# A two-layer conditioned trunk of gated FFNs and a gated mixer

A Trainium2 kernel in raw Bass, and a series of changes to it. Each change is traced through the code, then its result is given.

Each layer runs an FFN, a mixer and a second FFN, and each of these blocks starts with an RMS norm whose scale and shift come from modulation blocks that the GpSimd queue loads and the Vector engine sums. The SP queue streams weight chunks through a ring of four slots; the Scalar engine copies each chunk to `w_hi`, the Vector engine puts the remainder into `w_lo`, and PE adds three products per tile into PSUM. Semaphores order every hand-over: `raw_landed`, `hi_ready`, `lo_ready` and `chunk_used` for the ring, `gate_free` and `up_free` for the FFN banks, `ada_summed` and `ada_landed` for the modulation blocks. Many buffers share SBUF bytes: setup inputs, FFN activations, mixer operands and the final output are declared in blocks that give their space back. The same semaphore chains must therefore also order accesses to different buffers at the same address.

## The inputs

The reference program's inputs, by name, type and shape:

~~~text
x: float32 [1, 256, 1024]
c: float32 [1, 1024]
w_in: float32 [2, 1024, 8192]
gmlp_ws: float32 [2, 8, 128, 128]
gmlp_b: float32 [2, 8, 128]
hgrn_lb_logits: float32 [2, 1024]
w_branch_a: float32 [2, 1024, 1024]
w_branch_b: float32 [2, 1024, 1024]
w_out: float32 [2, 1024, 1024]
ffn_w13: float32 [2, 2, 1024, 5632]
ffn_w2: float32 [2, 2, 2816, 1024]
norm_w: float32 [2, 3, 1024]
ada_w: float32 [2, 1024, 9216]
ada_b: float32 [2, 9216]
final_norm_w: float32 [1024]
~~~

## The kernel

This version passes the check below. Parts that the changes do not touch are left out, as marked.

~~~python
from contextlib import ExitStack
import numpy as np
import concourse.bass as bass
from concourse import mybir
F32 = mybir.dt.float32
F32R = mybir.dt.float32r
U8 = mybir.dt.uint8
ALU = mybir.AluOpType
ACT = mybir.ActivationFunctionType
P = 128
DEPTH = 2
D = 1024
T = 256
KT = D // P
NT = T // P
HID = 2816
HT = HID // P
EPS = 1e-6
HEADS = 8
N_ADA = 9
RING = 4
CHUNK = 1024
KC = 4
JC = 256
PAIRS = HID // JC
ADA_BLOCKS = N_ADA * D // 256
FFN_CHUNKS = 4 * PAIRS + HT
SEGMENTS = (3, 2, 1, 0, 4, 5, 6, 7)
GROUPS = 16
MIX_CHUNKS = 4 * GROUPS + 3 * 8
LAYER_CHUNKS = 2 * FFN_CHUNKS + MIX_CHUNKS
ALL_CHUNKS = DEPTH * LAYER_CHUNKS
FFN_JOBS = 2 * PAIRS
PROJ_JOBS = 2 * GROUPS
MIX_JOBS = PROJ_JOBS + 12
LAYER_JOBS = 2 * FFN_JOBS + MIX_JOBS
LEVELS = (1, 2, 4, 8, 16, 32, 64)
MIX_READS = 2 + 4 * (1 + len(LEVELS)) + 4 + 2
ADA_PLAN = {0: (8, 11, 2, 3), 1: (36, 11, 2, 1), 2: (58, 11, 0, 3), 3: (72, 0, 0, 0)}
ADA_MIX = (32, 4)
ROW_C, ROW_LB, ROW_NW, ROW_FN, ROWS = 0, 8, 24, 72, 80
def trunk(nc, x, c, w_in, gmlp_ws, gmlp_b, lb_logits, w_a, w_b, w_o, w13, w2, norm_w, ada_w, ada_b,
          final_w, ident_in, level_mask_in, tril_in, out):
    ctx = ExitStack()
    with ctx:
        def sb(name, shape, dt=F32, stack=ctx):
            return stack.enter_context(nc.sbuf_tensor(name, shape, dt))
        def sem(name):
            return ctx.enter_context(nc.semaphore(name))
        raw = sb("raw", [P, RING, CHUNK])
        w_hi = sb("w_hi", [P, RING, CHUNK], F32R)
        w_lo = sb("w_lo", [P, RING, CHUNK], F32R)
        ada_raw = sb("ada_raw", [P, 2, KT, 256])
        ada_acc = sb("ada_acc", [P, 2, 256])
# ... lines 55 to 68 left out
        tril = sb("tril", [P, P])
        level_mask = sb("level_mask", [P, len(LEVELS), P], U8)
        lb_t = sb("lb_t", [P, 6, HEADS])
        bias_row = sb("bias_row", [1, HEADS, P])
        ln_stats = sb("ln_stats", [P, 16, 6])
        ln_mv = sb("ln_mv", [P, 16, 2])
        ln_rstd = sb("ln_rstd", [P, 16])
        ws_t = sb("ws_t", [P, HEADS, P])
        with ExitStack() as tmp:
            silu_a = sb("silu_a", [P, 2, 512], F32, tmp)
            gated = sb("gated", [P, 2, 512], F32, tmp)
        norm_tmp = sb("norm_tmp", [P, KT, T])
        with ExitStack() as tmp:
            g_hi = sb("g_hi", [P, HT, T], F32R, tmp)
            g_lo = sb("g_lo", [P, HT, T], F32R, tmp)
        def unit(name, dt=F32, stack=ctx):
            return sb(name, [P, KT, T], dt, stack)
        with ExitStack() as tmp:
            rows_in = sb("rows_in", [P, 3, P], F32, tmp)
            x_in = sb("x_in", [P, NT, D], F32, tmp)
            mask_in = sb("mask_in", [P, len(LEVELS), P], F32, tmp)
            y_out = sb("y_out", [P, NT, D], F32, tmp)
            y_t = sb("y_t", [P, KT, T], F32, tmp)
        with ExitStack() as tmp:
            yb_hi = unit("yb_hi", F32R, tmp)
            yb_lo = unit("yb_lo", F32R, tmp)
        key = unit("key")
        query = unit("query")
        logf = unit("logf")
        pair = unit("pair")
        decay = unit("decay")
        score = unit("score")
        val = unit("val")
        with ExitStack() as tmp:
            v_gate = unit("v_gate", F32, tmp)
        ya_hi = unit("ya_hi", F32R)
        u_gate = unit("u_gate")
        ya_lo = unit("ya_lo", F32R)
        ga = unit("ga")
# ... lines 108 to 110 left out
        bank = [ctx.enter_context(nc.psum_tensor(f"bank{i}", [P, 512], F32)) for i in range(8)]
        raw_landed = [sem(f"raw_landed{i}") for i in range(RING)]
        hi_ready, lo_ready, chunk_used = (sem(n) for n in ("hi_ready", "lo_ready", "chunk_used"))
        gate_free, up_free = sem("gate_free"), sem("up_free")
        g_hi_ready, g_lo_ready = sem("g_hi_ready"), sem("g_lo_ready")
        proj_taken, branch_taken = sem("proj_taken"), sem("branch_taken")
        small_landed, x_landed, const_landed = sem("small_landed"), sem("x_landed"), sem("const_landed")
        ws_landed, bias_landed = sem("ws_landed"), sem("bias_landed")
        ones_ready, consts_ready, setup_v = sem("ones_ready"), sem("consts_ready"), sem("setup_v")
        rows_turned, params_ready, c_ready = sem("rows_turned"), sem("params_ready"), sem("c_ready")
        x_turned, h_loaded = sem("x_turned"), sem("h_loaded")
        ada_landed = [sem("ada_landed0"), sem("ada_landed1")]
        ada_summed, ada_reduced, mod_ready = sem("ada_summed"), sem("ada_reduced"), sem("mod_ready")
        h_ready, sq_ready, sum_ready, rms_ready = sem("h_ready"), sem("sq_ready"), sem("sum_ready"), sem("rms_ready")
        t_ready, x_hi_ready, x_lo_ready, vv = sem("t_ready"), sem("x_hi_ready"), sem("x_lo_ready"), sem("vv")
# ... lines 126 to 136 left out
        def ffn_chunk0(f):
            return (f // 2) * LAYER_CHUNKS + (f % 2) * (FFN_CHUNKS + MIX_CHUNKS)
        def ffn_job0(f):
            return (f // 2) * LAYER_JOBS + (f % 2) * (FFN_JOBS + MIX_JOBS)
        def mix_chunk0(l):
            return l * LAYER_CHUNKS + FFN_CHUNKS
        def mix_job0(l):
            return l * LAYER_JOBS + FFN_JOBS
        def job_bank(j):
            return bank[4 + j % 4]
        norm_bank = {0: bank[2], 1: bank[7], 2: bank[0], 3: bank[7], 4: bank[7], 5: bank[0], 6: bank[7]}
        def halves(t, m):
            flat = t[:, :, :].rearrange("p h t -> p (h t)")
            return flat.rearrange("p (b two m) -> p b two m", two=2, m=m)
        block = ctx.enter_context(nc.Block())
        w13_v = w13.rearrange("l w (q k p) c -> l w q p k c", k=KC, p=P)
        w2_v = w2.rearrange("l w (k p) c -> l w p k c", p=P)
        in_v = w_in.rearrange("l (q k p) c -> l q p k c", k=KC, p=P)
        mix_v = [w.rearrange("l (q k p) c -> l q p k c", k=KC, p=P) for w in (w_a, w_b, w_o)]
        @block.sync
        def _(sp):
            def load(slot, src, wait):
                if wait is not None:
                    sp.wait_ge(lo_ready, wait)
                dst = raw[:, slot, :]
                if len(src.shape) == 3:
                    dst = dst.rearrange("p (k c) -> p k c", k=KC)
                sp.dma_start(dst, src).then_inc(raw_landed[slot], 16)
            def ffn(f):
                l, w, c0 = f // 2, f % 2, ffn_chunk0(f)
                def pair_loads(p, first):
                    for i in range(4):
                        col = p * JC + (i // 2) * HID
                        load((c0 + i) % RING, w13_v[l, w, i % 2][:, :, bass.ds(col, JC)],
                             None if first else c0 + 4 * p + i - RING + 1)
                if f == 0:
                    pair_loads(0, True)
                    with sp.Fori(1, PAIRS) as p:
                        pair_loads(p, False)
                else:
                    with sp.Fori(0, PAIRS) as p:
                        pair_loads(p, False)
                d0 = c0 + 4 * PAIRS
                with sp.Fori(0, HT // 4) as t:
                    for i in range(4):
                        load((d0 + i) % RING, w2_v[l, w][:, bass.ds(4 * t + i, 1), :].rearrange("p k c -> p (k c)"),
                             d0 + 4 * t + i - RING + 1)
                for k in range(HT // 4 * 4, HT):
                    load((d0 + k) % RING, w2_v[l, w][:, k, :], d0 + k - RING + 1)
            def mixer(l):
                c0 = mix_chunk0(l)
                for half in range(2):
                    with sp.Fori(0, 4) as s:
                        first = s * D + 4 * D if half else s * -D + 3 * D
                        for i in range(8):
                            at = c0 + 32 * half + i
                            load(at % RING, in_v[l, i % 2][:, :, bass.ds(first + (i // 2) * JC, JC)],
                                 at + 8 * s - RING + 1)
                for b in range(3):
                    for i in range(8):
                        at = c0 + 64 + 8 * b + i
                        load(at % RING, mix_v[b][l, i % 2][:, :, (i // 2) * JC:(i // 2 + 1) * JC], at - RING + 1)
            for l in range(DEPTH):
                ffn(2 * l)
                mixer(l)
                ffn(2 * l + 1)
            for n in range(NT):
                sp.wait_ge(y_copied, 4 * (n + 1))
                sp.dma_start(out[0, n * P:(n + 1) * P, :], y_out[:, n, :]).then_inc(y_stored, 16)
            sp.wait_ge(y_stored, 16 * NT)
        ada_v = ada_w.rearrange("l (k p) c -> l p k c", p=P)
        @block.gpsimd
        def _(pool):
            def ada_load(n, blk, parity, wait=True):
                if wait:
                    pool.wait_ge(ada_summed, KT * n - KT)
                l, b = blk
                pool.dma_start(ada_raw[:, parity, :, :], ada_v[l][:, :, bass.ds(b * 256, 256)]).then_inc(ada_landed[parity], 16)
            def ws_load(l):
                if l:
                    pool.wait_ge(mix_read, MIX_READS * l)
                    pool.wait_ge(mix_scored, MIX_READS * l)
                pool.dma_start(ws_raw[:, :, :], gmlp_ws[l].rearrange("g t s -> t g s")).then_inc(ws_landed, 16)
                pool.dma_start(bias_row[:, :, :], gmlp_b[l:l + 1]).then_inc(bias_landed, 16)
            for n in range(8):
                ada_load(n, (0, n), n % 2, n >= 2)
            ws_load(0)
            def ada_phase(f):
                n0, in_w13, per_loop, rest = ADA_PLAN[f]
                l, b0 = n0 // ADA_BLOCKS, n0 % ADA_BLOCKS
                if not in_w13:
                    return
                count = in_w13 + 5 * per_loop + rest
                with pool.Fori(0, count // 2) as t:
                    for i in range(2):
                        ada_load(n0 + 2 * t + i, (l, b0 + 2 * t + i), i)
                if count % 2:
                    ada_load(n0 + count - 1, (l, b0 + count - 1), (count - 1) % 2)
            ada_phase(0)
            for n in range(ADA_MIX[0], ADA_MIX[0] + ADA_MIX[1]):
                ada_load(n, (0, n), n % 2)
            ada_phase(1)
            ws_load(1)
            ada_phase(2)
        @block.scalar
        def _(act):
            nxt = [0]
            def split(chunk, slot, wait_slot=True):
                act.wait_ge(raw_landed[slot], 16 * (chunk // RING + 1))
                if wait_slot:
                    act.wait_ge(chunk_used, chunk - RING + 1)
                nc.scalar.activation(w_hi[:, slot, :], raw[:, slot, :], ACT.Copy).then_inc(hi_ready, 1)
            def split_at(base, step, i):
                c = base + i
                slot = c % RING
                act.wait_ge(raw_landed[slot], 16 * (c // RING + 1) + 16 * step)
                act.wait_ge(chunk_used, c - RING + 1 + RING * step)
                nc.scalar.activation(w_hi[:, slot, :], raw[:, slot, :], ACT.Copy).then_inc(hi_ready, 1)
            def advance(n):
                for _ in range(n):
                    if nxt[0] < ALL_CHUNKS:
                        split(nxt[0], nxt[0] % RING, nxt[0] >= RING)
                        nxt[0] += 1
            act.dma_start(rows_in[ROW_C:ROW_C + 8, 0, :], c.rearrange("o (k p) -> (o k) p", p=P)).then_inc(small_landed, 16)
            act.dma_start(rows_in[ROW_LB:ROW_NW, 0, :], lb_logits.rearrange("l (k p) -> (l k) p", p=P)).then_inc(small_landed, 16)
            act.dma_start(rows_in[ROW_NW:ROW_FN, 0, :], norm_w.rearrange("l s (k p) -> (l s k) p", p=P)).then_inc(small_landed, 16)
            act.dma_start(rows_in[ROW_FN:ROWS, 0, :], final_w.rearrange("(k p) -> k p", p=P)).then_inc(small_landed, 16)
            act.dma_start(rows_in[0:72, 1:3, :], ada_b.rearrange("l (k p) -> k l p", p=P)).then_inc(small_landed, 16)
            act.dma_start(ident[:, :], ident_in).then_inc(small_landed, 16)
            act.dma_start(x_in[:, :, :], x[0].rearrange("(n p) d -> p n d", p=P)).then_inc(x_landed, 16)
            act.dma_start(tril[:, :], tril_in).then_inc(const_landed, 16)
            act.dma_start(mask_in[:, :, :], level_mask_in).then_inc(const_landed, 16)
            act.sem_inc(gate_free, 2)
            act.wait_ge(params_ready, 2)
            nc.scalar.activation(c_act[:, :], params[:, ROW_C:ROW_C + KT], ACT.Silu).then_inc(c_ready, 1)
            act.wait_ge(softmax_v, 1)
            nc.scalar.activation(lb_t[:, 2:4, :], lb_t[:, 0:2, :], ACT.Exp).then_inc(softmax_a, 1)
            act.wait_ge(softmax_v, 2)
            nc.scalar.activation(lb_t[:, 5, :], lb_t[:, 4, :], ACT.Ln).then_inc(softmax_a, 1)
            for q in range(4):
                act.wait_ge(x_turned, q + 1)
                nc.scalar.activation(h[:, 2 * q:2 * q + 2, :].rearrange("p k t -> p (k t)"), bank[4 + q][:, :], ACT.Copy).then_inc(h_ready, 2)
            advance(4)
            def norm(n):
                for m in range(KT):
                    act.wait_ge(h_ready, KT * n + m + 1)
                    nc.scalar.activation(norm_tmp[:, m, :], h[:, m, :], ACT.Square).then_inc(sq_ready, 1)
                act.wait_ge(sum_ready, n + 1)
                nc.scalar.activation(rstd[:, :], norm_bank[n][:, 0:T], ACT.Sqrt, bias=eps_t[:, 0:1], scale=1.0 / D).then_inc(rms_ready, 1)
                if n == 3 * DEPTH:
                    return
                shift = (3 * n) * KT
                for m in range(KT):
                    act.wait_ge(t_ready, KT * n + m + 1)
                    nc.scalar.activation(x_hi[:, m, :], norm_tmp[:, m, :], ACT.Identity, bias=mod[:, shift + m:shift + m + 1]).then_inc(x_hi_ready, 1)
            def ffn(f):
                c0, j0 = ffn_chunk0(f), ffn_job0(f)
                n_split = nxt[0]
                def gate(p, parity):
                    act.wait_ge(chunk_used, c0 + 4 * p + 2)
                    act.wait_ge(up_free, PAIRS * f + p + 1)
                    nc.scalar.activation(silu_a[:, parity, :], job_bank(j0 + 2 * parity)[:, :], ACT.Silu).then_inc(gate_free, 1)
                    act.wait_ge(up_free, PAIRS * f + p + 3)
                    dst = g_hi[:, bass.ds(2 * p, 2), :] if not isinstance(p, int) else g_hi[:, 2 * p:2 * p + 2, :]
                    nc.scalar.activation(dst.rearrange("p k t -> p (k t)"), gated[:, parity, :], ACT.Copy).then_inc(g_hi_ready, 1)
                with act.Fori(0, PAIRS // 2) as t:
# ... lines 303 to 316 left out
            def mixer(l):
                c0, j0 = mix_chunk0(l), mix_job0(l)
                def take(g, fn, dst, token_major=False, **kw):
                    for j in (2 * g, 2 * g + 1):
                        act.wait_ge(chunk_used, c0 + 2 * j + 2)
                        src, q = job_bank(j0 + j), j % 4
                        if token_major:
                            d = dst[:, :, :].rearrange("p k t -> p (k t)").rearrange("p (n d) -> p n d", n=NT)[:, :, q * JC:(q + 1) * JC]
                            s = src[:, :].rearrange("p (n d) -> p n d", n=NT)
                        else:
                            d = dst[:, 2 * q:2 * q + 2, :].rearrange("p k t -> p (k t)")
                            s = src[:, :]
                        nc.scalar.activation(d, s, fn, **kw).then_inc(proj_taken, 1)
                def level(n, m):
                    act.wait_ge(suffix_ready, 8 * l + n + 1)
                    d, pre = halves(decay, m), halves(logf, m)
                    nc.scalar.activation(d[:, :, 0, :], d[:, :, 0, :], ACT.Exp).then_inc(decay_ready, 1)
                    nc.scalar.activation(d[:, :, 1, :], pre[:, :, 1, :], ACT.Exp).then_inc(decay_ready, 1)
                steps = 3 if l == 0 else 6
                fa = [steps * 0 + (0 if l == 0 else 4)]
                fv = [l]
                def f_step(out_, in_, fn, wait_self=True, **kw):
                    if wait_self:
                        act.wait_ge(f_act, fa[0])
                    nc.scalar.activation(out_, in_, fn, **kw).then_inc(f_act, 1)
                    fa[0] += 1
# ... lines 343 to 394 left out
                for b in range(4):
                    act.wait_ge(o_done, 4 * l + b + 1)
                    nc.scalar.activation(o_t[:, 2 * b:2 * b + 2, :].rearrange("p k t -> p (k t)"), bank[b][:, :], ACT.Copy)
                    nc.scalar.activation(sq_o[:, 2 * b:2 * b + 2, :].rearrange("p k t -> p (k t)"), bank[b][:, :], ACT.Square).then_inc(o_taken, 1)
                advance(4)
                take(14, ACT.Sigmoid, gb)
                for b in range(4):
                    act.wait_ge(o_summed, 4 * l + b + 1)
                    r = rms_o[:, 2 * b:2 * b + 2, :].rearrange("p k t -> p (k t)")
                    nc.scalar.activation(r, bank[b][:, :], ACT.Ln, bias=eps_t[:, 0:1], scale=1.0 / P).then_inc(aa, 1)
                act.wait_ge(aa, 4 * (l + 1))
                rl = rms_o[:, :, :].rearrange("p k t -> p (k t)")
                nc.scalar.activation(rl, rl, ACT.Exp, scale=-0.5).then_inc(o_rms, 1)
                advance(4)
                take(15, ACT.Sigmoid, gb)
                advance(4)
                act.wait_ge(yb_full, l + 1)
                nc.scalar.activation(yb_hi[:, :, :].rearrange("p k t -> p (k t)"), o_t[:, :, :].rearrange("p k t -> p (k t)"), ACT.Copy).then_inc(yb_hi_ready, 1)
                advance(8)
                for b in range(4):
                    act.wait_ge(m_full, 4 * l + b + 1)
                    nc.scalar.activation(ya_hi[:, 2 * b:2 * b + 2, :].rearrange("p k t -> p (k t)"), ga[:, 2 * b:2 * b + 2, :].rearrange("p k t -> p (k t)"), ACT.Copy).then_inc(m_hi_ready, 1)
                    if b < 2:
                        advance(2)
                advance(8)
            for l in range(DEPTH):
                norm(3 * l)
                ffn(2 * l)
                norm(3 * l + 1)
                mixer(l)
                norm(3 * l + 2)
                ffn(2 * l + 1)
            norm(3 * DEPTH)
            for q in range(8):
                act.wait_ge(y_turned, q + 1)
                nc.scalar.activation(y_out[:, q // 4, (q % 4) * 256:(q % 4 + 1) * 256], bank[q][:, 0:256], ACT.Copy).then_inc(y_copied, 1)
        @block.vector
        def _(dve):
            nxt = [0]
            def low(c, slot, value):
                dve.wait_ge(hi_ready, value)
                nc.vector.tensor_tensor(w_lo[:, slot, :], raw[:, slot, :], w_hi[:, slot, :], ALU.subtract).then_inc(lo_ready, 1)
            def advance(n):
                for _ in range(n):
                    if nxt[0] < ALL_CHUNKS:
                        low(nxt[0], nxt[0] % RING, nxt[0] + 1)
                        nxt[0] += 1
            def flat(t):
                return t[:, :, :].rearrange("p k t -> p (k t)")
            chain = [0]
            def link(ins):
                chain[0] += 1
                ins.then_inc(vv, 1)
                dve.wait_ge(vv, chain[0])
            def ada_part(n, parity, acc, k):
                wk = ada_raw[:, parity, k, :]
                if k == 0:
                    last = nc.vector.tensor_scalar(acc, wk, c_act[:, 0:1], None, ALU.mult)
                else:
                    dve.wait_ge(ada_summed, KT * n + k)
                    last = nc.vector.scalar_tensor_tensor(out=acc, in0=wk, scalar=c_act[:, k:k + 1], in1=acc, op0=ALU.mult, op1=ALU.add)
                last.then_inc(ada_summed, 1)
            def ada_block(n, acc):
                dve.wait_ge(ada_landed[n % 2], 16 * (n // 2 + 1))
                for k in range(KT):
                    ada_part(n, n % 2, acc, k)
            nc.vector.memset(ones[:, :], 1.0).then_inc(ones_ready, 1)
            nc.vector.memset(eps_t[:, 0:1], EPS).then_inc(consts_ready, 1)
            nc.vector.memset(eps_t[:, 1:2], 1.0).then_inc(consts_ready, 1)
            dve.sem_inc(up_free, 2)
            dve.wait_ge(rows_turned, 1)
            nc.vector.tensor_copy(params[:, :], bank[1][:, 0:ROWS]).then_inc(params_ready, 1)
            nc.vector.tensor_copy(adab[:, :], bank[1][:, 128:128 + 144]).then_inc(params_ready, 1)
            dve.wait_ge(params_ready, 2)
            l0, l1 = params[:, ROW_LB:ROW_LB + 8], params[:, ROW_LB + 8:ROW_LB + 16]
            link(nc.vector.tensor_tensor(lb_t[:, 4, :], l0, l1, ALU.max))
            link(nc.vector.tensor_tensor(lb_t[:, 0, :], l0, lb_t[:, 4, :], ALU.subtract))
            nc.vector.tensor_tensor(lb_t[:, 1, :], l1, lb_t[:, 4, :], ALU.subtract).then_inc(softmax_v, 1)
            dve.wait_ge(softmax_a, 1)
            nc.vector.tensor_tensor(lb_t[:, 4, :], lb_t[:, 2, :], lb_t[:, 3, :], ALU.add).then_inc(softmax_v, 1)
            dve.wait_ge(softmax_a, 2)
            link(nc.vector.reciprocal(lb_t[:, 3, :], lb_t[:, 4, :]))
            link(nc.vector.tensor_tensor(lb_t[:, 0, :], lb_t[:, 0, :], lb_t[:, 5, :], ALU.subtract))
            link(nc.vector.tensor_tensor(lb_t[:, 1, :], lb_t[:, 1, :], lb_t[:, 5, :], ALU.subtract))
            link(nc.vector.tensor_tensor(lb_t[:, 2, :], lb_t[:, 2, :], lb_t[:, 3, :], ALU.mult))
            dve.wait_ge(const_landed, 32)
            nc.vector.tensor_copy(level_mask[:, :, :], mask_in[:, :, :])
            dve.wait_ge(c_ready, 1)
            for n in range(8):
                if n >= 2:
                    dve.wait_ge(ada_reduced, n - 1)
                ada_block(n, ada_acc[:, n % 2, :])
            dve.wait_ge(ada_reduced, 8)
            nc.vector.tensor_tensor(mod[:, 0:16], bank[0][:, 0:16], adab[:, 0:16], ALU.add).then_inc(mod_ready, 1)
            advance(4)
            mods = [1]
            def norm(n):
                final = n == 3 * DEPTH
                g = (3 * n) * KT
                if not final:
                    l, s = n // 3, n % 3
                    dve.wait_ge(mod_ready, mods[0])
                    nw = params[:, ROW_NW + 8 * n:ROW_NW + 8 * n + 8]
                    link(nc.vector.scalar_tensor_tensor(out=scale_a[:, :], in0=mod[:, g + KT:g + 2 * KT], scalar=1.0, in1=nw, op0=ALU.add, op1=ALU.mult))
                    scale = scale_a[:, :]
                else:
                    scale = params[:, ROW_FN:ROW_FN + 8]
                dve.wait_ge(rms_ready, n + 1)
                link(nc.vector.reciprocal(rstd[:, :], rstd[:, :]))
                def low_x(m):
                    dve.wait_ge(x_hi_ready, KT * n + m + 1)
                    nc.vector.scalar_tensor_tensor(out=x_lo[:, m, :], in0=norm_tmp[:, m, :], scalar=mod[:, g + m:g + m + 1], in1=x_hi[:, m, :], op0=ALU.add, op1=ALU.subtract).then_inc(x_lo_ready, 1)
                for m in range(KT):
                    dst = y_t if final else norm_tmp
                    nc.vector.scalar_tensor_tensor(out=dst[:, m, :], in0=h[:, m, :], scalar=scale[:, m:m + 1], in1=rstd[:, :], op0=ALU.mult, op1=ALU.mult).then_inc(y_ready if final else t_ready, 1)
                    if not final and m >= 2:
                        low_x(m - 2)
                if not final:
                    low_x(KT - 2)
                    low_x(KT - 1)
            def residual(n, factor, tile):
                g = (3 * (n - 1) + 2) * KT
                link(nc.vector.tensor_scalar(coef[:, :], mod[:, g:g + KT], 1.0, factor, ALU.add, ALU.mult))
                for m in range(KT):
                    src = tile(m)
                    nc.vector.scalar_tensor_tensor(out=h[:, m, :], in0=src, scalar=coef[:, m:m + 1], in1=h[:, m, :], op0=ALU.mult, op1=ALU.add).then_inc(h_ready, 1)
            def ffn(f):
# ... lines 522 to 524 left out
                def up(p, parity):
                    dve.wait_ge(gate_free, PAIRS * f + p + 3)
                    dve.wait_ge(chunk_used, f0 + 4 * p + 4)
                    nc.vector.tensor_tensor(gated[:, parity, :], silu_a[:, parity, :], job_bank(j0 + 2 * parity + 1)[:, :], ALU.mult).then_inc(up_free, 1)
                    dve.wait_ge(g_hi_ready, PAIRS * f + p + 1)
                    k = slice(2 * p, 2 * p + 2) if isinstance(p, int) else bass.ds(2 * p, 2)
                    nc.vector.tensor_tensor(g_lo[:, k, :].rearrange("p k t -> p (k t)"), gated[:, parity, :], g_hi[:, k, :].rearrange("p k t -> p (k t)"), ALU.subtract).then_inc(g_lo_ready, 1)
                def ada_step(n, landed, parity, ks):
                    if ks[0] == 0:
                        dve.wait_ge(ada_landed[parity], landed)
                        dve.wait_ge(ada_reduced, n - 1)
                    for k in ks:
                        ada_part(n, parity, ada_acc[:, parity, :], k)
                def landed_count(n):
                    return 16 * (n // 2 + 1)
                with dve.Fori(0, PAIRS // 2) as t:
                    for parity in range(2):
                        for i in range(4):
                            if in_w13:
                                ada_step(n0 + 2 * t + parity, landed_count(n0 + parity) + 16 * t, parity, (2 * i, 2 * i + 1))
                            low(None, (c0 + i) % RING, c0 + 4 * parity + i + 1 + 8 * t)
                        up(2 * t + parity, parity)
                nxt[0] += 8 * (PAIRS // 2)
                if in_w13:
                    n = n0 + PAIRS - 1
                    for i in range(4):
                        ada_step(n, landed_count(n), 0, (2 * i, 2 * i + 1))
                        advance(1)
                else:
                    advance(4)
                up(PAIRS - 1, 0)
# ... lines 556 to 563 left out
                with dve.Fori(0, left // 4) as t:
                    for i in range(4):
                        if per_loop:
                            par = (n1 + i // 2) % 2
                            ada_step(n1 + 2 * t + i // 2, landed_count(n1 + i // 2) + 16 * t, par, range(4 * (i % 2), 4 * (i % 2) + 4))
                        low(None, (c0 + i) % RING, c0 + i + 1 + 4 * t)
                nxt[0] += left // 4 * 4
                advance(left % 4)
# ... lines 572 to 584 left out
            def mixer(l):
# ... lines 586 to 588 left out
                def wait_scored():
                    dve.wait_ge(mix_scored, read[0] + 1)
                    read[0] += 1
                fv = [l]
                dve.wait_ge(ws_landed, 16 * (l + 1))
                dve.wait_ge(const_landed, 32)
                nc.vector.tensor_tensor(ws_raw[:, :, :], ws_raw[:, :, :], tril[:, :].unsqueeze(1).to_broadcast([P, HEADS, P]), ALU.mult).then_inc(ws_masked, 1)
                advance(4)
# ... lines 597 to 599 left out
                advance(4)
                f0 = 0 if l == 0 else 4
                dl, fl = flat(decay), flat(logf)
                dve.wait_ge(f_act, f0 + 4)
                nc.vector.scalar_tensor_tensor(out=fl, in0=fl, scalar=0.0, in1=dl, op0=ALU.min, op1=ALU.subtract).then_inc(f_vec, 1)
                fv[0] += 1
                if l > 0:
                    def per_head(row):
                        return lb_t[:, row, :].unsqueeze(2).to_broadcast([P, HEADS, T])
# ... lines 609 to 621 left out
                    fv[0] += 1
                else:
                    advance(2)
                advance(2)
                def suffix(n, m):
                    pre, d = halves(logf, m), halves(decay, m)
                    mid = pre[:, :, 0, m - 1:m].to_broadcast([P, KT * T // (2 * m), m])
                    if n:
                        dve.wait_ge(vv, chain[0])
                    nc.vector.tensor_tensor(d[:, :, 0, :], mid, pre[:, :, 0, :], ALU.subtract).then_inc(suffix_ready, 1)
                def pairs(n, m):
                    pre, d, w = halves(logf, m), halves(decay, m), halves(pair, m)
                    dve.wait_ge(decay_ready, 16 * l + 2 * n + 2)
                    if n:
                        dve.wait_ge(mix_scored, read[0])
                    nc.vector.tensor_tensor(w[:, :, 0, :], halves(key, m)[:, :, 0, :], d[:, :, 0, :], ALU.mult)
                    nc.vector.tensor_tensor(w[:, :, 1, :], halves(query, m)[:, :, 1, :], d[:, :, 1, :], ALU.mult).then_inc(pair_ready, 1)
                    if m < P:
                        mid = pre[:, :, 0, m - 1:m].to_broadcast([P, KT * T // (2 * m), m])
                        chain[0] += 1
                        nc.vector.tensor_tensor(pre[:, :, 1, :], pre[:, :, 1, :], mid, ALU.add).then_inc(vv, 1)
                def merge(n):
                    for b in range(4):
                        wait_scored()
                        s = score[:, 2 * b:2 * b + 2, :].rearrange("p h (n t) -> p (h n) t", n=NT)
                        src = bank[b][:, :].rearrange("p (a t) -> p a t", t=P)
                        mask = level_mask[:, n, :].unsqueeze(1).to_broadcast([P, 4, P])
                        nc.vector.copy_predicated(s, mask, src).then_inc(mix_read, 1)
                dve.wait_ge(f_vec, fv[0])
# ... lines 651 to 758 left out
                def tile(m):
                    jj = 8 + m // 2
                    if m % 2 == 0:
                        dve.wait_ge(chunk_used, c0 + 64 + 2 * jj + 2)
                    return job_bank(j0 + PROJ_JOBS + jj)[:, (m % 2) * T:(m % 2 + 1) * T]
# ... lines 764 to 773 left out
        def _(pe):
            def mm(out_, lhs, rhs, start, stop=False):
                return nc.tensor.matmul(out_, lhs, rhs, start=start, stop=stop, skip_group_check=True)
            def tiles(slot, k, m):
                at = k * JC + m * P
                return w_hi[:, slot, at:at + P], w_lo[:, slot, at:at + P]
            def three(out_, w, xs, start):
                (wh, wl), (xh, xl) = w, xs
                mm(out_, wh, xh, start)
                mm(out_, wh, xl, False)
                return mm(out_, wl, xh, False)
            def job(b, slot0, waits, src, token_major=False, ready=None):
                hi, lo = src
                for q in range(2):
                    slot = (slot0 + q) % RING
                    pe.wait_ge(lo_ready, waits[q])
                    for k in range(KC):
# ... lines 791 to 793 left out
                        for m in range(2):
                            start = kk == 0 and m == 0
                            dst = b[:, m * T:(m + 1) * T]
                            if token_major:
# ... lines 798 to 802 left out
                                last = mm(dst, xt[1], whl[0], False)
                            else:
                                last = three(dst, tiles(slot, k, m), (hi[:, kk, :], lo[:, kk, :]), start)
                    if q == 0:
                        last.then_inc(chunk_used, 1)
                return last
            def reduce_block(n, acc, dst):
                pe.wait_ge(ada_summed, KT * (n + 1))
                mm(dst[:, 0:1], acc[:, 0:P], ones[:, 0:1], True, True)
                mm(dst[:, 1:2], acc[:, P:2 * P], ones[:, 0:1], True, True).then_inc(ada_reduced, 1)
# ... lines 813 to 826 left out
            def norm(n):
                for m in range(KT):
                    pe.wait_ge(sq_ready, KT * n + m + 1)
                    last = mm(norm_bank[n][:, 0:T], ones[:, :], norm_tmp[:, m, :], m == 0, m == KT - 1)
                last.then_inc(sum_ready, 1)
            def ffn(f):
# ... lines 833 to 837 left out
                def do_pair(p, parity):
                    for i, free in enumerate((gate_free, up_free)):
                        pe.wait_ge(free, PAIRS * f + p + 1)
                        at = c0 + 4 * p + 2 * i + 1
                        last = job(job_bank(j0 + 2 * parity + i), c0 + 2 * i, (at, at + 1), src)
                        last.then_inc(chunk_used, 1)
                    if in_w13:
                        reduce_at(n0 + p, parity, bank[0], 2 * p)
                def reduce_at(n_, parity, b, col):
                    pe.wait_ge(ada_summed, KT * n_ + KT)
                    acc = ada_acc[:, parity, :]
                    for m in range(2):
                        dst = b[:, bass.ds(col + m, 1)] if not isinstance(col, int) else b[:, col + m:col + m + 1]
                        last = mm(dst, acc[:, m * P:(m + 1) * P], ones[:, 0:1], True, True)
                    last.then_inc(ada_reduced, 1)
# ... lines 853 to 859 left out
                n1 = n0 + PAIRS
                def down(k, slot, first=False):
                    pe.wait_ge(lo_ready, d0 + k + 1)
                    pe.wait_ge(g_lo_ready, PAIRS * f + PAIRS)
                    ks = slice(k, k + 1) if isinstance(k, int) else bass.ds(k, 1)
                    hi = g_hi[:, ks, :].rearrange("p k t -> p (k t)")
                    lo = g_lo[:, ks, :].rearrange("p k t -> p (k t)")
                    for m in range(KT):
                        w = w_hi[:, slot, m * P:(m + 1) * P], w_lo[:, slot, m * P:(m + 1) * P]
                        last = three(bank[m // 2][:, (m % 2) * T:(m % 2 + 1) * T], w, (hi, lo), first and m % 2 == 0)
                    last.then_inc(chunk_used, 1)
                for k in range(2):
                    down(k, (d0 + k) % RING, k == 0)
                with pe.Fori(0, 5) as t:
                    for i in range(4):
                        down(4 * t + 2 + i, (d0 + 2 + i) % RING)
                        if per_loop and i % 2 == 1:
                            q = i // 2
# ... lines 878 to 881 left out
            def mod_count(f):
                return {0: 2, 1: 5, 2: 7}[f]
            def mixer(l):
# ... lines 885 to 889 left out
                def group(g, token_major=False):
                    for j in (2 * g, 2 * g + 1):
                        if j >= 4:
                            pe.wait_ge(proj_taken, PROJ_JOBS * l + j - 3)
                        at = c0 + 2 * j
                        last = job(job_bank(j0 + j), at, (at + 1, at + 2), src, token_major)
                        last.then_inc(chunk_used, 1)
                def wait_bank():
                    pe.wait_ge(mix_read, done[0] - 3)
                def scored(last):
                    last.then_inc(mix_scored, 1)
                    done[0] += 1
                def score_level(lhs, rhs):
                    for b in range(4):
                        if done[0] >= m0 + 6:
                            wait_bank()
                        for i in range(4):
                            hh, nn = 2 * b + i // 2, i % 2
                            last = mm(bank[b][:, i * P:(i + 1) * P], lhs[:, hh, nn * P:(nn + 1) * P], rhs[:, hh, nn * P:(nn + 1) * P], True, True)
                        scored(last)
# ... lines 910 to 918 left out
                pe.wait_ge(proj_taken, PROJ_JOBS * l + 8)
                pe.wait_ge(f_vec, 1 if l == 0 else 6)
                score_level(key, query)
                for n in range(4):
# ... lines 923 to 937 left out
                for n in range(4, 7):
                    if n == 4:
                        group(9, True)
                    else:
                        group(5 + n)
                    pe.wait_ge(pair_ready, 8 * l + n + 1)
# ... lines 944 to 969 left out
                def out_jobs(b, operand, ready, per_tile):
                    for q in range(4):
                        jj = 4 * b + q
                        if jj < 4:
                            pe.wait_ge(proj_taken, PROJ_JOBS * l + PROJ_JOBS - 3 + jj)
                        else:
                            pe.wait_ge(branch_taken, 8 * l + jj - 3)
                        pe.wait_ge(ready, per_tile)
                        at = c0 + 64 + 2 * jj
                        job(job_bank(j0 + PROJ_JOBS + jj), at, (at + 1, at + 2), operand).then_inc(chunk_used, 1)
                out_jobs(0, (ya_hi, ya_lo), ya_lo_ready, l + 1)
                out_jobs(1, (yb_hi, yb_lo), yb_lo_ready, l + 1)
# ... lines 982 to 991 left out
                norm(3 * l + 2)
                ffn(2 * l + 1)
            norm(3 * DEPTH)
            for n in range(NT):
                for q in range(4):
                    for i in range(2):
                        k = 2 * q + i
                        pe.wait_ge(y_ready, k + 1)
                        last = nc.tensor.transpose(bank[4 * n + q][:, i * P:(i + 1) * P], y_t[:, k, n * P:(n + 1) * P], ident[:, :])
                    last.then_inc(y_turned, 1)
_INS = ['x', 'c', 'w_in', 'gmlp_ws', 'gmlp_b', 'hgrn_lb_logits', 'w_branch_a', 'w_branch_b', 'w_out',
        'ffn_w13', 'ffn_w2', 'norm_w', 'ada_w', 'ada_b', 'final_norm_w']
def _constants():
    i = np.arange(P)
    s, t = i[:, None], i[None, :]
    masks = [(s // (2 * m) == t // (2 * m)) & (s % (2 * m) < m) & (t % (2 * m) >= m) for m in LEVELS]
    return {
        'ident': np.eye(P, dtype=np.float32),
        'level_mask': np.ascontiguousarray(np.stack(masks, 1).astype(np.float32)),
        'tril': np.tril(np.ones((P, P), np.float32)),
    }
def kernel(**inputs):
    import concourse.bacc as _bacc
    from concourse.bass_utils import run_bass_kernel_spmd as _run
    nc = _bacc.Bacc("TRN2", target_bir_lowering=False, num_devices=1)
    arrays = {f"in_{n}": np.ascontiguousarray(inputs[n]) for n in _INS}
    arrays.update({f"const_{n}": a for n, a in _constants().items()})
    args = [nc.dram_tensor(n, a.shape, mybir.dt.from_np(a.dtype), kind="ExternalInput").ap() for n, a in arrays.items()]
    args.append(nc.dram_tensor("y", (1, T, D), F32, kind="ExternalOutput").ap())
    trunk(nc, *args)
    r = _run(nc, [arrays], core_ids=[0])
    return r.results[0]["y"]
~~~

## The check

Each version is built for the chip and then run in the instruction-level simulator with its race detector on. The run must end, and the outputs must be finite and agree with the reference within bounds. A version can fail by a data race (a PSUM bank conflict among them), a semaphore race, a deadlock, NaN or inf, wrong values, a read of memory that it has not written, or a refusal by the build. The simulator fills memory that was never written with NaN and refuses most reads of bytes that still belong to an earlier tile.

## Change 1, to the kernel above

~~~diff
--- before.py
+++ after.py
@@ -477,8 +477,6 @@
             link(nc.vector.tensor_tensor(lb_t[:, 0, :], lb_t[:, 0, :], lb_t[:, 5, :], ALU.subtract))
             link(nc.vector.tensor_tensor(lb_t[:, 1, :], lb_t[:, 1, :], lb_t[:, 5, :], ALU.subtract))
             link(nc.vector.tensor_tensor(lb_t[:, 2, :], lb_t[:, 2, :], lb_t[:, 3, :], ALU.mult))
-            dve.wait_ge(const_landed, 32)
-            nc.vector.tensor_copy(level_mask[:, :, :], mask_in[:, :, :])
             dve.wait_ge(c_ready, 1)
             for n in range(8):
                 if n >= 2:
~~~

The change deletes the Vector engine's setup wait on `const_landed` and its `tensor_copy` from `mask_in` into `level_mask`. Two things are to be checked: whether `level_mask` is written before `copy_predicated` in `merge` reads it, and whether the multiply of `ws_raw` by `tril` in `mixer` still follows a wait that covers the load of `tril`.

`merge` takes its predicate from `level_mask[:, n, :]`. The printed load fills `mask_in`, and the deleted `tensor_copy` carried it into `level_mask`. Without it `copy_predicated` reads bytes never written, in `mixer(0)`. For `tril`, `mixer` still has `dve.wait_ge(const_landed, 32)` before the multiply: 16 from each of two loads, so this place holds.

A third place is met earlier, in `ffn(0)`. The blocks of `g_hi` and `mask_in` both start behind `norm_tmp`. Counted from there, `g_hi` fills bytes 0 to 22,527 of a partition; `mask_in` follows `rows_in` (1,536) and `x_in` (8,192), at 9,728 to 13,311. `gate` writes 2,048 bytes of `g_hi` per pair, and pair 4 covers 8,192 to 10,239.

`gate` waits on `chunk_used` and `up_free`. The Vector engine raises `up_free`, and its setup wait on `const_landed` is gone; the printed one left is in `mixer`. The Scalar engine issued the load itself, but only the full semaphore count shows that a DMA has landed. The write of `g_hi` is unordered against the DMA write of `mask_in`.

Verdict: it fails with a data race.

Result: the version failed with a data race.

~~~text
RaceCondition: Single-core race (core 0)
WRITE(g_hi) without proper synchronization with prior op WRITE(mask_in) that updates const_landed to 32, but this WRITE only waited on const_landed >= 0. The prior op is SDMA packets on HWDGE queue of Activation (qActDynamicHW) engines 0,1,2,3,4,5,6,7,8,9,10,11,12,13,14,15 (#8 on engine 0).
Prior Instruction I-1006 : ACT DMACopy out=[dt.float32@mask_in_set:[[896, 128], [1, 896]]] in=[dt.float32@const_level_mask_set:[[896, 128], [1, 896]]] queue=qActDynamicHW mode=Copy oob_is_err=True cce_op=AluOpType.bypass single_packet=False ant_dge_precooked=True  update:S[const_landed]+=16
[cut]
~~~

## Change 2, to the kernel above

~~~diff
--- before.py
+++ after.py
@@ -86,7 +86,6 @@
         with ExitStack() as tmp:
             rows_in = sb("rows_in", [P, 3, P], F32, tmp)
             x_in = sb("x_in", [P, NT, D], F32, tmp)
-            mask_in = sb("mask_in", [P, len(LEVELS), P], F32, tmp)
             y_out = sb("y_out", [P, NT, D], F32, tmp)
             y_t = sb("y_t", [P, KT, T], F32, tmp)
         with ExitStack() as tmp:
@@ -187,10 +186,10 @@
                 c0 = mix_chunk0(l)
                 for half in range(2):
                     with sp.Fori(0, 4) as s:
-                        first = s * D + 4 * D if half else s * -D + 3 * D
+                        seg = 4 + s if half else 3 - s
                         for i in range(8):
                             at = c0 + 32 * half + i
-                            load(at % RING, in_v[l, i % 2][:, :, bass.ds(first + (i // 2) * JC, JC)],
+                            load(at % RING, in_v[l, i % 2][:, :, bass.ds(seg * D + (i // 2) * JC, JC)],
                                  at + 8 * s - RING + 1)
                 for b in range(3):
                     for i in range(8):
@@ -265,7 +264,7 @@
             act.dma_start(ident[:, :], ident_in).then_inc(small_landed, 16)
             act.dma_start(x_in[:, :, :], x[0].rearrange("(n p) d -> p n d", p=P)).then_inc(x_landed, 16)
             act.dma_start(tril[:, :], tril_in).then_inc(const_landed, 16)
-            act.dma_start(mask_in[:, :, :], level_mask_in).then_inc(const_landed, 16)
+            act.dma_start(level_mask[:, :, :], level_mask_in).then_inc(const_landed, 16)
             act.sem_inc(gate_free, 2)
             act.wait_ge(params_ready, 2)
             nc.scalar.activation(c_act[:, :], params[:, ROW_C:ROW_C + KT], ACT.Silu).then_inc(c_ready, 1)
@@ -477,8 +476,6 @@
             link(nc.vector.tensor_tensor(lb_t[:, 0, :], lb_t[:, 0, :], lb_t[:, 5, :], ALU.subtract))
             link(nc.vector.tensor_tensor(lb_t[:, 1, :], lb_t[:, 1, :], lb_t[:, 5, :], ALU.subtract))
             link(nc.vector.tensor_tensor(lb_t[:, 2, :], lb_t[:, 2, :], lb_t[:, 3, :], ALU.mult))
-            dve.wait_ge(const_landed, 32)
-            nc.vector.tensor_copy(level_mask[:, :, :], mask_in[:, :, :])
             dve.wait_ge(c_ready, 1)
             for n in range(8):
                 if n >= 2:
@@ -1007,7 +1004,7 @@
     masks = [(s // (2 * m) == t // (2 * m)) & (s % (2 * m) < m) & (t % (2 * m) >= m) for m in LEVELS]
     return {
         'ident': np.eye(P, dtype=np.float32),
-        'level_mask': np.ascontiguousarray(np.stack(masks, 1).astype(np.float32)),
+        'level_mask': np.ascontiguousarray(np.stack(masks, 1).astype(np.uint8)),
         'tril': np.tril(np.ones((P, P), np.float32)),
     }
 def kernel(**inputs):
~~~

The change loads `level_mask` directly as uint8, drops `mask_in` and its copy, and computes the mixer's load column from a segment index `seg`. Two things are to be checked: whether a wait on `const_landed` orders the load of `level_mask` before `copy_predicated` in `merge`, and whether `y_out` and `y_t`, at their new addresses, overlap only buffers whose accesses are ordered against theirs.

The Activation queue loads `tril` and `level_mask`, each adding 16 to `const_landed`. In `mixer` the Vector engine passes `dve.wait_ge(const_landed, 32)` before its first multiply. Only both full counts make 32, and `merge` issues `copy_predicated` later on that engine, so the mask has landed. Constant and tile are both uint8, so this hardware-generated DMA casts nothing.

Behind `rows_in` and `x_in`, `y_out` now takes bytes 9,728 to 17,919 of the shared region and `y_t` 17,920 to 26,111. They lie over `g_hi`, `g_lo`, `yb_lo`, `query`, `logf` and `pair`. `y_t` is written in `norm(6)` after `rms_ready` 7. That needs `sum_ready` 7 from PE, whose matmuls complete in program order, behind the mixer's and every `down` read. It also needs `h_ready` from the last residual, behind the Vector engine's earlier work. The Scalar queue is FIFO. `y_out` is written after `y_turned`, whose transposes wait for `y_ready`, later still.

`seg` is 3, 2, 1, 0, then 4 to 7, so `seg * D` equals the old `first`.

Verdict: it passes the check.

Result: the version passed the check.

## Change 3, on top of change 2

~~~diff
--- before.py
+++ after.py
@@ -208,7 +208,7 @@
         def _(pool):
             def ada_load(n, blk, parity, wait=True):
                 if wait:
-                    pool.wait_ge(ada_summed, KT * n - KT)
+                    pool.wait_ge(ada_summed, n - 1)
                 l, b = blk
                 pool.dma_start(ada_raw[:, parity, :, :], ada_v[l][:, :, bass.ds(b * 256, 256)]).then_inc(ada_landed[parity], 16)
             def ws_load(l):
~~~

The change makes `ada_load` wait for `ada_summed` to reach `n - 1` where it waited for `KT * n - KT`. Two things are to be checked: whether every `ada_part` read of block `n - 2` in `ada_raw` is finished before block `n` is loaded into that slot, and whether each wait on `ada_landed` shows that the block about to be summed has landed.

Each `ada_part` adds one to `ada_summed`, so a block makes KT = 8 increments. Block n goes into slot n % 2, last held by block n - 2, whose eighth read is counted at KT * (n - 1), which is 8 for n = 2. The new wait for n = 2 is 1. That count comes from part k = 0 of block 0, and part k = 1 itself starts on `dve.wait_ge(ada_summed, KT * n + k)`, the same 1. GpSimd then issues a DMA over all eight rows of slot 0 while the parts k = 1 to 7 have still to read `ada_raw[:, parity, k, :]`. Nothing orders that write after those reads.

Blocks 0, 2 and 4 should bring `ada_landed[0]` to 16, 32 and 48. Block 4 now waits for `ada_summed` 3, which block 0 alone supplies, so loads 2 and 4 can be in flight together. The Trainium skill's DMA page says each of 16 engines posts its own increment, so 32 can mix both loads and prove neither. This second fault comes later, because block 2 is issued first. The load of block 2 already races with the sum of block 0.

Verdict: it fails with a data race.

Result: the version failed with a data race.

~~~text
RaceCondition: Single-core race (core 0)
WRITE(ada_raw) without proper synchronization with prior op READ(ada_raw) which is DVE instruction #15, but this WRITE is only synchronized with DVE instructions through #14. The current op is SDMA packets on SWDGE queue 0 (qPoolDynamic) engines 0,1,2,3,4,5,6,7,8,9,10,11,12,13,14,15 (#2 on engine 0).
Prior Instruction I-2700 : DVE TensorScalarPtr wait:S[ada_summed]>=1 out=[dt.float32@ada_acc_set:[[512, 128], [1, 256]]] in=[dt.float32@ada_raw_set+256:[[4096, 128], [1, 256]], dt.float32@c_act_set+1:[[8, 128], [1, 1]], dt.float32@ada_acc_set:[[512, 128], [1, 256]]] op0=AluOpType.mult reverse0=False op1=AluOpType.add reverse1=False apply_transpose=False is_tensor_scalar_addr=False is_scalar_tensor_tensor=True is_tensor_tensor_scan=False negate_second_output=False  update:S[ada_summed]++1
[cut]
~~~
